# Even/odd token order inside each 128-row block, with woven moving operands in the column-major projections, and zero-padded rotary keys in the first attention

A Trainium2 kernel in Tile, reviewed for correctness before it was run.

## The reference

~~~python
import math
import jax, jax.numpy as jnp
from jax import lax
import numpy as np
D_MODEL = 2048
BATCH = 1
SEQ = 256
DEPTH = 2
N_A_LAYERS = DEPTH // 2
N_B_LAYERS = DEPTH - N_A_LAYERS
MLA_HEADS = 16
Q_LORA = 512
KV_LORA = 512
QK_NOPE = 128
QK_ROPE = 64
V_HEAD = 128
ROPE_THETA = 10000.0
ATTN_Q_BLOCK = 128
MOBA_HEADS = 16
MOBA_HEAD = D_MODEL // MOBA_HEADS
MOBA_BLOCK = 256
MOBA_TOPK = 3
MOBA_Q_CHUNK = 32
REL_BUCKETS = 32
REL_MAX_DIST = 128
D_FF = 5632
CONV_WIDTH = 3
EPS = 1e-6
NEG = -1e30
kernel_name = 'hybrid_mla_moba_yoco'
def rms_norm(x, g):
    xf = x.astype(jnp.float32)
    y = xf * lax.rsqrt(jnp.mean(xf * xf, axis=-1, keepdims=True) + EPS)
    return (y * g.astype(jnp.float32)).astype(x.dtype)
def rope(x, pos):
    half = x.shape[-1] // 2
    inv = ROPE_THETA ** (-jnp.arange(half, dtype=jnp.float32) / half)
    ang = (pos.astype(jnp.float32)[..., None] * inv)[:, :, None, :]
    cos, sin = jnp.cos(ang), jnp.sin(ang)
    x1 = x[..., :half].astype(jnp.float32)
    x2 = x[..., half:].astype(jnp.float32)
    return jnp.concatenate([x1 * cos - x2 * sin, x1 * sin + x2 * cos], axis=-1).astype(x.dtype)
def rel_bucket(dist):
    n = jnp.maximum(dist, 0)
    max_exact = REL_BUCKETS // 2
    nf = jnp.maximum(n, 1).astype(jnp.float32)
    large = max_exact + (jnp.log(nf / max_exact) / math.log(REL_MAX_DIST / max_exact)
                         * (REL_BUCKETS - max_exact)).astype(jnp.int32)
    large = jnp.minimum(large, REL_BUCKETS - 1)
    return jnp.where(n < max_exact, n, large)
def causal_dense_attention(q, k, v, scale):
    B, S, H, Dq = q.shape
    nq = S // ATTN_Q_BLOCK
    qb = q.reshape(B, nq, ATTN_Q_BLOCK, H, Dq).transpose(1, 0, 2, 3, 4)
    k_idx = jnp.arange(S)
    def one_block(args):
        i, qblk = args
        logits = jnp.einsum('bqhd,bkhd->bhqk', qblk, k).astype(jnp.float32) * scale
        q_idx = i * ATTN_Q_BLOCK + jnp.arange(ATTN_Q_BLOCK)
        mask = k_idx[None, :] <= q_idx[:, None]
        logits = jnp.where(mask[None, None], logits, NEG)
        p = jax.nn.softmax(logits, axis=-1).astype(v.dtype)
        return jnp.einsum('bhqk,bkhd->bqhd', p, v)
    out = lax.map(one_block, (jnp.arange(nq), qb))
    return out.transpose(1, 0, 2, 3, 4).reshape(B, S, H, v.shape[-1])
def mla_mixer(xn, pos, w_in, q_norm_g, w_q_up, kv_norm_g, w_kv_up, w_o):
    B, S, _ = xn.shape
    h = xn @ w_in
    c_q, c_kv, k_r = jnp.split(h, [Q_LORA, Q_LORA + KV_LORA], axis=-1)
    q = (rms_norm(c_q, q_norm_g) @ w_q_up).reshape(B, S, MLA_HEADS, QK_NOPE + QK_ROPE)
    q = jnp.concatenate([q[..., :QK_NOPE], rope(q[..., QK_NOPE:], pos)], axis=-1)
    kv = (rms_norm(c_kv, kv_norm_g) @ w_kv_up).reshape(B, S, MLA_HEADS, QK_NOPE + V_HEAD)
    k_nope, v = kv[..., :QK_NOPE], kv[..., QK_NOPE:]
    k_r = rope(k_r[:, :, None, :], pos)
    k = jnp.concatenate([k_nope, jnp.broadcast_to(k_r, (B, S, MLA_HEADS, QK_ROPE))], axis=-1)
    o = causal_dense_attention(q, k, v, (QK_NOPE + QK_ROPE) ** -0.5)
    return o.reshape(B, S, MLA_HEADS * V_HEAD) @ w_o
def shared_moba_kv(h, pos, kv_norm_g, w_kv):
    B, S, _ = h.shape
    kv = rms_norm(h, kv_norm_g) @ w_kv
    k, v = jnp.split(kv, 2, axis=-1)
    nb = -(-S // MOBA_BLOCK)
    pad = nb * MOBA_BLOCK - S
    k = jnp.pad(k, ((0, 0), (0, pad), (0, 0))).reshape(B, nb, MOBA_BLOCK, MOBA_HEADS, MOBA_HEAD)
    v = jnp.pad(v, ((0, 0), (0, pad), (0, 0))).reshape(B, nb, MOBA_BLOCK, MOBA_HEADS, MOBA_HEAD)
    k_mean = jnp.mean(k.astype(jnp.float32), axis=2).astype(k.dtype)
    pos_kb = jnp.pad(pos, ((0, 0), (0, pad))).reshape(B, nb, MOBA_BLOCK)
    return k, v, k_mean, pos_kb
def moba_attention_seq(q, kb, vb, kmean, pos_q, pos_kb, bias_hb):
    S, H, Dk = q.shape
    NB = kb.shape[0]
    topk = min(MOBA_TOPK, NB)
    scale = Dk ** -0.5
    nchunk = S // MOBA_Q_CHUNK
    qc = q.reshape(nchunk, MOBA_Q_CHUNK, H, Dk)
    pc = pos_q.reshape(nchunk, MOBA_Q_CHUNK)
    kbT = kb.transpose(2, 0, 1, 3)
    vbT = vb.transpose(2, 0, 1, 3)
    head_ix = jnp.arange(H)
    blk_ix = jnp.arange(NB)
    def one_chunk(args):
        c, qq, pq = args
        t = c * MOBA_Q_CHUNK + jnp.arange(MOBA_Q_CHUNK)
        own = (c * MOBA_Q_CHUNK) // MOBA_BLOCK
        gate = jnp.einsum('qhd,nhd->qhn', qq, kmean).astype(jnp.float32)
        gate = jnp.where((blk_ix < own)[None, None, :], gate, -jnp.inf)
        _, sel = lax.top_k(gate, topk)
        valid = sel < own
        k_sel = kbT[head_ix[None, :, None], sel]
        v_sel = vbT[head_ix[None, :, None], sel]
        p_sel = pos_kb[sel]
        s_sel = jnp.einsum('qhd,qhnld->qhnl', qq, k_sel).astype(jnp.float32) * scale
        s_sel = s_sel + bias_hb[head_ix[None, :, None, None], rel_bucket(pq[:, None, None, None] - p_sel)]
        s_sel = jnp.where(valid[..., None], s_sel, NEG)
        k_own = lax.dynamic_index_in_dim(kb, own, 0, keepdims=False)
        v_own = lax.dynamic_index_in_dim(vb, own, 0, keepdims=False)
        p_own = lax.dynamic_index_in_dim(pos_kb, own, 0, keepdims=False)
        s_own = jnp.einsum('qhd,lhd->qhl', qq, k_own).astype(jnp.float32) * scale
        s_own = s_own + bias_hb[head_ix[None, :, None], rel_bucket(pq[:, None, None] - p_own[None, None, :])]
        causal = (own * MOBA_BLOCK + jnp.arange(MOBA_BLOCK))[None, :] <= t[:, None]
        s_own = jnp.where(causal[:, None, :], s_own, NEG)
        logits = jnp.concatenate([s_sel.reshape(MOBA_Q_CHUNK, H, topk * MOBA_BLOCK), s_own], axis=-1)
        p = jax.nn.softmax(logits, axis=-1).astype(vb.dtype)
        p_s = p[..., :topk * MOBA_BLOCK].reshape(MOBA_Q_CHUNK, H, topk, MOBA_BLOCK)
        p_o = p[..., topk * MOBA_BLOCK:]
        return (jnp.einsum('qhnl,qhnld->qhd', p_s, v_sel)
                + jnp.einsum('qhl,lhd->qhd', p_o, v_own))
    out = lax.map(one_chunk, (jnp.arange(nchunk), qc, pc))
    return out.reshape(S, H, vb.shape[-1])
def moba_mixer(xn, pos, w_q, w_o, rel_bias, kb, vb, kmean, pos_kb):
    B, S, _ = xn.shape
    q = (xn @ w_q).reshape(B, S, MOBA_HEADS, MOBA_HEAD)
    o = jax.vmap(moba_attention_seq, in_axes=(0, 0, 0, 0, 0, 0, None))(
        q, kb, vb, kmean, pos, pos_kb, rel_bias.T)
    return o.reshape(B, S, MOBA_HEADS * MOBA_HEAD) @ w_o
def conv_glu_ffn(xn, w_in, conv_w, conv_b, w_out):
    S = xn.shape[1]
    h = xn @ w_in
    hp = jnp.pad(h, ((0, 0), (CONV_WIDTH - 1, 0), (0, 0)))
    h = sum(hp[:, j:j + S] * conv_w[j] for j in range(CONV_WIDTH)) + conv_b
    gate, up = jnp.split(h, 2, axis=-1)
    return (jax.nn.gelu(gate, approximate=True) * up) @ w_out
def setup_inputs(seed: int = 0) -> dict:
    key = jax.random.key(seed)
    ks = jax.random.split(key, 20)
    f32 = jnp.float32
    def w(k, shape, fan_in):
        return jax.random.normal(k, shape, f32) * (fan_in ** -0.5)
    def gain(k, shape):
        return 1.0 + 0.02 * jax.random.normal(k, shape, f32)
    x = jax.random.normal(ks[0], (BATCH, SEQ, D_MODEL), f32)
    offs = jax.random.randint(ks[1], (BATCH, 1), 0, 1024, dtype=jnp.int32)
    positions = jnp.arange(SEQ, dtype=jnp.int32)[None, :] + offs
    return {
        'x': x,
        'positions': positions,
        'norm_gains': gain(ks[2], (DEPTH, 4, D_MODEL)),
        'a_w_in': w(ks[3], (N_A_LAYERS, D_MODEL, Q_LORA + KV_LORA + QK_ROPE), D_MODEL),
        'a_q_norm': gain(ks[4], (N_A_LAYERS, Q_LORA)),
        'a_w_q_up': w(ks[5], (N_A_LAYERS, Q_LORA, MLA_HEADS * (QK_NOPE + QK_ROPE)), Q_LORA),
        'a_kv_norm': gain(ks[6], (N_A_LAYERS, KV_LORA)),
        'a_w_kv_up': w(ks[7], (N_A_LAYERS, KV_LORA, MLA_HEADS * (QK_NOPE + V_HEAD)), KV_LORA),
        'a_w_o': w(ks[8], (N_A_LAYERS, MLA_HEADS * V_HEAD, D_MODEL), MLA_HEADS * V_HEAD),
        'b_kv_norm': gain(ks[9], (D_MODEL,)),
        'b_w_kv': w(ks[10], (D_MODEL, 2 * MOBA_HEADS * MOBA_HEAD), D_MODEL),
        'b_w_q': w(ks[11], (N_B_LAYERS, D_MODEL, MOBA_HEADS * MOBA_HEAD), D_MODEL),
        'b_w_o': w(ks[12], (N_B_LAYERS, MOBA_HEADS * MOBA_HEAD, D_MODEL), MOBA_HEADS * MOBA_HEAD),
        'rel_bias': 0.1 * jax.random.normal(ks[13], (REL_BUCKETS, MOBA_HEADS), f32),
        'ffn_w_in': w(ks[14], (DEPTH, D_MODEL, 2 * D_FF), D_MODEL),
        'ffn_conv_w': w(ks[15], (DEPTH, CONV_WIDTH, 2 * D_FF), CONV_WIDTH),
        'ffn_conv_b': 0.02 * jax.random.normal(ks[16], (DEPTH, 2 * D_FF), f32),
        'ffn_w_out': w(ks[17], (DEPTH, D_FF, D_MODEL), D_FF),
    }
def reference(x, positions, norm_gains, a_w_in, a_q_norm, a_w_q_up, a_kv_norm, a_w_kv_up, a_w_o,
              b_kv_norm, b_w_kv, b_w_q, b_w_o, rel_bias, ffn_w_in, ffn_conv_w, ffn_conv_b, ffn_w_out):
    h = x
    shared = None
    for layer in range(DEPTH):
        g = norm_gains[layer]
        if layer == N_A_LAYERS:
            shared = shared_moba_kv(h, positions, b_kv_norm, b_w_kv)
        xn = rms_norm(h, g[0])
        if layer < N_A_LAYERS:
            mix = mla_mixer(xn, positions, a_w_in[layer], a_q_norm[layer], a_w_q_up[layer],
                            a_kv_norm[layer], a_w_kv_up[layer], a_w_o[layer])
        else:
            j = layer - N_A_LAYERS
            kb, vb, kmean, pos_kb = shared
            mix = moba_mixer(xn, positions, b_w_q[j], b_w_o[j], rel_bias, kb, vb, kmean, pos_kb)
        h = h + rms_norm(mix, g[1])
        f = conv_glu_ffn(rms_norm(h, g[2]), ffn_w_in[layer], ffn_conv_w[layer],
                         ffn_conv_b[layer], ffn_w_out[layer])
        h = h + rms_norm(f, g[3])
    return h
_drawn_inputs = setup_inputs
def setup_inputs(seed=0):
    import zlib
    import numpy as np
    out = dict(_drawn_inputs(seed))
    spreads = {}
    factors = {'a_q_norm': 3.634, 'b_kv_norm': 4.584}
    for name, (base, spread) in spreads.items():
        noise = np.random.default_rng([zlib.crc32(name.encode()), seed]).standard_normal(out[name].shape)
        drawn = base * np.exp(spread * noise) if base else spread * noise
        out[name] = __import__('jax').numpy.asarray(drawn.astype(out[name].dtype))
    for name, factor in factors.items():
        out[name] = (out[name] * factor).astype(out[name].dtype)
    return out
~~~

## The kernel before

This version passed the check below.

Parts that the change does not touch are left out, as marked.

~~~python
import math
from contextlib import ExitStack
import numpy as np
import concourse.bass as bass
import concourse.tile as tile
from concourse import mybir
from concourse._compat import with_exitstack
from concourse.masks import make_identity
F32 = mybir.dt.float32
F32R = mybir.dt.float32r
BF16 = mybir.dt.bfloat16
I32 = mybir.dt.int32
AF = mybir.ActivationFunctionType
OP = mybir.AluOpType
AX = mybir.AxisListType
P = 128
S = 256
D = 2048
KB = D // P
H = 16
NOPE, ROPE, VH, HD = 128, 64, 128, 128
LORA = 512
LKB = LORA // P
FF = 5632
NF = FF // P
EPS = 1e-6
NEG = -1e30
BUCKETS, MAXD = 32, 128
NK = 384
WT = 1024
WARM0, WARM1 = 10, 6
def _consts():
    half = ROPE // 2
    inv = (np.float32(10000.0) ** (-np.arange(half, dtype=np.float32) / np.float32(half))).astype(np.float32)
    ex = BUCKETS // 2
    thr = [-3e38] + [float(b) for b in range(1, ex)]
    thr += [float(math.ceil(ex * (MAXD / ex) ** ((b - ex) / (BUCKETS - ex)) - 1e-9)) for b in range(ex, BUCKETS)]
    q = np.arange(P)[:, None]
    k = np.arange(P)[None, :]
    diag = np.where(k <= q, 0.0, NEG).astype(np.float32)
    mask = np.concatenate([diag, np.zeros((P, P), np.float32), diag], axis=1)
    c = np.zeros((P, NK + half + 1), np.float32)
    c[:, :NK] = mask
    c[:, NK:NK + half] = inv[None, :]
    c[:, NK + half] = np.tile(np.array(thr, np.float32), P // BUCKETS)
    return c
@with_exitstack
def hybrid(ctx: ExitStack, tc: tile.TileContext, a: dict, out: bass.AP):
    nc = tc.nc
    cst = ctx.enter_context(tc.tile_pool(name="cst", bufs=1))
    big = ctx.enter_context(tc.tile_pool(name="big", bufs=30))
    wp = ctx.enter_context(tc.tile_pool(name="wp", bufs=3))
    tmp = ctx.enter_context(tc.tile_pool(name="tmp", bufs=2))
    psum = ctx.enter_context(tc.tile_pool(name="psum", bufs=8, space=bass.MemoryType.PSUM))
    ctx.enter_context(tc.manual_schedule())
    uid = [0]
    def nm(s):
        uid[0] += 1
        return f"{s}_{uid[0]}"
    def bank():
        return psum.tile([P, 512], F32, tag="ps", name=nm("ps"))
    def slot(dt, s):
        return big.tile([P, WT], dt, tag="big", name=nm(s))
    def by_k(t):
        return t.rearrange("p (k t) -> p k t", t=S)
    def by_t(t):
        return t.rearrange("p (t d) -> p t d", t=2)
    def t1(shape, dt, tag, bufs=2):
        return tmp.tile(shape, dt, tag=tag, bufs=bufs, name=nm(tag))
    def k2():
        return t1([P, 512], F32, "k2", 8)
    def split_hi(hi, src, g=None):
        nc.scalar.activation(hi, src, AF.Copy, scale=1.0 if g is None else g)
    def split_lo(lo, src, hi, g=None):
        if g is None:
            nc.vector.tensor_tensor(lo, src, hi.bitcast(F32), op=OP.subtract)
        else:
            nc.vector.scalar_tensor_tensor(lo, src, g, hi.bitcast(F32), op0=OP.mult, op1=OP.subtract)
    def split(hi, lo, src, g=None):
        split_hi(hi, src, g)
        split_lo(lo, src, hi, g)
    def parts(n, s):
        hi = [by_k(slot(F32R, s + "h")) for _ in range(n // 4)]
        lo = [by_k(slot(F32R, s + "l")) for _ in range(n // 4)]
        return (lambda kb: hi[kb // 4][:, kb % 4]), (lambda kb: lo[kb // 4][:, kb % 4])
    def pairs(n, s):
        xs = [slot(F32R, s).rearrange("p (k v t) -> p k v t", k=2, v=2) for _ in range(n // 2)]
        return (lambda kb: xs[kb // 2][:, kb % 2, 0]), (lambda kb: xs[kb // 2][:, kb % 2, 1]), xs
    gcol = cst.tile([P, 5 * KB + 2 * LKB], F32, name="gcol")
# ... lines 90 to 132 left out
    def load_to(i):
        while len(raws) <= min(i, len(plan) - 1):
            _, src, n, _ = plan[len(raws)]
            raw = wp.tile([P, WT], F32, tag="raw", bufs=4, name=nm("raw"))
# ... lines 137 to 144 left out
    def prepare_to(end):
        ahead = range(len(tiles), min(end, len(plan)))
        for i in ahead:
            load_to(i)
            hi = wp.tile([P, WT], F32R, tag="whi", bufs=3, name=nm("whi"))
            lo = wp.tile([P, WT], F32R, tag="wlo", bufs=3, name=nm("wlo"))
# ... lines 151 to 169 left out
    h = cst.tile([P, 2, D], F32, name="h")
# ... lines 171 to 174 left out
    def split_x_hi(kb):
        split_hi(x0[0](kb), x_raw(kb), gain(G_A, kb))
    def split_x_lo(kb):
        split_lo(x0[1](kb), x_raw(kb), x0[0](kb), gain(G_A, kb))
    def split_x(kb):
        split_x_hi(kb)
# ... lines 181 to 188 left out
    epst = cst.tile([P, 1], F32, name="epst")
    nc.vector.memset(epst, EPS)
    zero = cst.tile([P, 512], BF16, name="zero")
    nc.vector.memset(zero, 0.0)
    ident = cst.tile([P, P], F32, name="ident")
    make_identity(nc, ident)
    ones = cst.tile([P, P], F32, name="ones")
    nc.gpsimd.memset(ones, 1.0)
    con = cst.tile([P, NK + ROPE // 2 + 1], F32, name="con")
    mask = con[:, :NK]
    posc_i = cst.tile([P, 2], I32, name="posc_i")
    rel = cst.tile([P, 2, H], F32, name="rel")
    nc.gpsimd.memset(rel, 0.0)
    def load_small():
        nc.sync.dma_start(con, a["consts"])
        nc.sync.dma_start(posc_i, a["positions"].rearrange("o (t p) -> p (o t)", p=P))
        for kg in range(4):
            nc.gpsimd.dma_start(rel[kg * 32:(kg + 1) * 32, 0], a["rel_bias"])
            nc.gpsimd.dma_start(rel[kg * 32 + 1:(kg + 1) * 32, 1], a["rel_bias"][:BUCKETS - 1])
    def keep_warm(n):
        ps = bank()
        for _ in range(n):
            nc.tensor.matmul(ps, zero[:, :P], zero, start=True, stop=True)
    def sqrt_ready():
        junk = t1([P, 1], F32, "tot", 4)
# ... lines 214 to 225 left out
    def square_sum(src, acc):
        junk = k2()
        nc.scalar.activation(junk[:, :src.shape[-1]], src, AF.Square, accum_out=acc)
    def transpose_pair(src, ps):
        for j in range(2):
            for t in range(2):
                nc.tensor.transpose(ps[:, j * S + t * P:j * S + (t + 1) * P], src[:, t, j * P:(j + 1) * P], ident)
    def split_pair(ps, kb, pr, goff):
        def pieces():
            if goff is None:
                xs = pr[2][kb // 2]
                yield xs[:, :, 0], xs[:, :, 1], by_k(ps), None
            else:
                for j in range(2):
                    yield pr[0](kb + j), pr[1](kb + j), ps[:, j * S:(j + 1) * S], gain(goff, kb + j)
        return (lambda: [split_hi(hi, src, g) for hi, _, src, g in pieces()]), (lambda: [split_lo(lo, src, hi, g) for hi, lo, src, g in pieces()])
    def diag_rows(r):
        dg = k2()[:, :S]
        for t in range(2):
            nc.vector.tensor_scalar(dg[:, t * P:(t + 1) * P], ident, r[:, t:t + 1], None, op0=OP.mult)
        return dg
    def bcast_rows(dg):
        ps = bank()
        nc.tensor.matmul(ps[:, :S], ones, dg, start=True, stop=True)
        rb = t1([P, 2, S], F32, "rb", 1)
        for j in range(2):
            defer(0, "v1", lambda j=j: nc.vector.tensor_copy(rb[:, j], ps[:, :S]))
        return rb
    def mode_b(pss, w, x, kb, kn):
        ops = [(w[0], x[0](kb)), (w[1], x[0](kb)), (w[0], x[1](kb))]
        for o, (wt, xt) in enumerate(ops):
            for i in range(8):
                nc.tensor.matmul(pss[i // 2][:, (i % 2) * S:(i % 2 + 1) * S], wt[:, i * P:(i + 1) * P], xt,
                                 start=kb == 0 and o == 0 and i % 2 == 0, stop=kb == kn - 1 and o == 2, skip_group_check=True)
    def mode_a(pss, w, offs, cn, x, k0, kn, ts=(0, 1)):
        wh, wl = (t[:, :2 * cn].rearrange("p (a c b) -> p c b a", a=2, c=2) for t in w)
        for t in ts:
            for j, cs in enumerate(offs):
                kb = k0 + j
                xh = x[0](kb)[:, t * P:(t + 1) * P]
                xl = x[1](kb)[:, t * P:(t + 1) * P]
                for o, (xt, wt) in enumerate(((xh, wh), (xh, wl), (xl, wh))):
                    for i, c in enumerate(cs):
                        nc.tensor.matmul(pss[t][i][:, :cn], xt, wt[:, c], start=kb == 0 and o == 0, stop=kb == kn - 1 and o == 2)
    HALVES, EACH = [(0, 1)], [(0,), (1,)]
    def group_b(key, x, kn, step=None):
# ... lines 272 to 275 left out
            mode_b(pss, weights(*key, kb), x, kb, kn)
        return pss
    def group_p(key, x, kn, step=None):
        pss = None
        for kp in range(kn // 2):
            if step is not None:
                step(kp)
            w = weights(*key, kp)
            if pss is None:
                pss = [bank() for _ in range(4)]
            for j in range(2):
                kb = kp * 2 + j
                both = x[2][kp][:, j].rearrange("p v t -> p (v t)")
                def high():
                    for i in range(4):
                        nc.tensor.matmul(pss[i], w[0][:, (j * 4 + i) * P:(j * 4 + i + 1) * P], both, start=kb == 0, stop=kb == kn - 1, skip_group_check=True)
                def low():
                    for i in range(4):
                        nc.tensor.matmul(pss[i][:, :S], w[1][:, (j * 4 + i) * P:(j * 4 + i + 1) * P], x[0](kb), start=False, stop=False, skip_group_check=True)
                for f in (high, low) if kb == 0 else (low, high):
                    f()
        return pss
    def group_a(key, x, kn, step=None):
        pss = None
        for kb in range(kn):
            if step is not None:
                step(kb)
            w = weights(*key, kb)
            if pss is None:
                pss = [[bank() for _ in range(2)] for _ in range(2)]
            mode_a(pss, w, HALVES, 512, x, kb, kn)
        return pss
    def out_proj(wname, kn, x, gi, early, step=None):
        ssq = t1([P, 2, 3], F32, "ssqm", 2)
        mg, gr = {}, {}
        def load_g(ci):
            gr[ci] = k2()
            nc.gpsimd.dma_start(gr[ci], a["grow"][gi, ci].partition_broadcast(P))
        def gained(pt, ci, ts=(0, 1)):
            if ci not in mg:
                mg[ci] = by_t(slot(F32, "mg"))
            for t in ts:
                nc.vector.tensor_tensor(mg[ci][:, t], pt[t], gr[ci], op=OP.mult)
        def evac(pt, ci):
            defer(0, "v0", lambda: gained(pt, ci))
            for t in range(2):
                defer(0, "s0", lambda t=t: square_sum(pt[t], ssq[:, t, ci:ci + 1]))
        part = t1([P, 2], F32, "part", 2)
        last = t1([P, 2], F32, "last", 2)
        def partial():
            nc.vector.tensor_reduce(part, ssq, axis=AX.X, op=OP.add)
            nc.vector.tensor_scalar(part, part, 1.0 / D, EPS, op0=OP.mult, op1=OP.add)
        def step_a(kb):
            if step is not None:
# ... lines 330 to 336 left out
        for ci in range(2, 4):
            pss = [[bank()] for _ in range(2)]
            for kp in range(nt):
                if ci == 2 and kp < 2:
                    evac([pa[t][kp] for t in range(2)], kp)
                if kp == 2:
                    load_g(ci)
                    if ci == 3:
                        evac([pb[t][0] for t in range(2)], 2)
                        defer(0, "s0", sqrt_ready)
                        defer(1, "v1", partial)
                if ci == 2 or kp < nt - 3:
                    mode_a(pss, weights(wname + "_b", ci - 2, kp), EACH, 512, x, kp * 2, kn)
# ... lines 350 to 367 left out
    UN = 256
    def residual(mr, c0, c1, ts=(0, 1)):
        mg, rs = mr[:2]
        c, o = c0 // 512, c0 % 512
        for t in ts:
            nc.vector.scalar_tensor_tensor(h[:, t, c0:c1], mg[c][:, t, o:o + c1 - c0], rs[:, t:t + 1], h[:, t, c0:c1], op0=OP.mult, op1=OP.add)
    def residual_early(mr):
        for c in range(2):
            residual(mr, c * 512, (c + 1) * 512, [0])
    def norm_T_group(mr, key, goff, step=None, fill=None):
# ... lines 378 to 392 left out
        sq_at = {2: 0, 3: 1, 5: 2, 6: 3, 8: 4, 9: 5, 10: 6, 11: 7}
        st = {}
        def stp(kb):
            if kb in tr_at:
                hi, lo = unit_T(tr_at[kb])
                defer(0, "s0", hi)
                defer(0, "v1", lo)
            if kb in res_at:
                u = res_at[kb]
                defer(0, "v1", lambda: residual(mr, u * UN, (u + 1) * UN, [1] if u < 4 else [0, 1]))
            if kb == 0:
                defer(0, "v1", mr[2])
            if kb in sq_at:
                c, t = divmod(sq_at[kb], 2)
                defer(0, "s1", lambda: square_sum(h[:, t, c * 512:(c + 1) * 512], ssq[:, t, c:c + 1]))
            if kb == 12:
                defer(0, "v1", lambda: st.update(r=rstd_of(ssq, D, "rx")))
                defer(1, "v0", lambda: st.update(dg=diag_rows(st["r"])))
            if kb == 14:
                st["rb"] = bcast_rows(st["dg"])
            if step is not None:
                step(kb)
        pss = group_b(key, x, KB, stp)
        return x, st, pss
    def ffn(l, mr, gx, gi, extra=None):
        cw = t1([P, 2 * NF, 4], F32, "cw", 1)
        nc.gpsimd.dma_start(cw, a["conv"][l])
        x, st, pss = norm_T_group(mr, ("w_ffn_in0", l), gx)
        g = parts(NF, "g")
        def halves(f):
            for q in range(2):
                yield cw[:, q * NF + f], slice(q * S, (q + 1) * S)
        def act(f, evac):
            hs, ac = k2(), k2()
            ga, au = ac[:, :S], ac[:, S:]
            def taps(q):
                wc, sl = list(halves(f))[q]
                hq, aq = hs[:, sl], ac[:, sl]
                nc.vector.scalar_tensor_tensor(aq[:, 1:], hq[:, :S - 1], wc[:, 1:2], aq[:, 1:], op0=OP.mult, op1=OP.add)
                nc.vector.scalar_tensor_tensor(aq[:, 2:], hq[:, :S - 2], wc[:, 0:1], aq[:, 2:], op0=OP.mult, op1=OP.add)
            evac(hs)
            defer(1, "s0", lambda: [nc.scalar.activation(ac[:, sl], hs[:, sl], AF.Identity, bias=wc[:, 3:4], scale=wc[:, 2:3]) for wc, sl in halves(f)])
            defer(1, "v1", lambda: taps(0))
            defer(2, "v0", lambda: taps(1))
            defer(2, "s0", lambda: nc.scalar.activation(ga, ga, AF.Gelu_apprx_tanh))
            defer(3, "v0", lambda: nc.vector.tensor_tensor(ga, ga, au, op=OP.mult))
            defer(3, "s0", lambda: split_hi(g[0](f), ga))
            defer(3, "v1", lambda: split_lo(g[1](f), ga, g[0](f)))
        def rb2():
            return st["rb"].rearrange("p a b -> p (a b)")
        def evac_first(ps):
            return lambda hs: defer(1, "v0", lambda: nc.vector.tensor_tensor(hs, ps, rb2(), op=OP.mult))
        def evac_pair(pss):
            def f(hs):
                cross = k2()
                for q in range(2):
                    sl = slice(q * S, (q + 1) * S)
                    defer(0, "s0", lambda q=q, sl=sl: nc.scalar.activation(cross[:, sl], pss[q][:, S:], AF.Copy))
                    defer(0, "v1", lambda q=q, sl=sl: nc.vector.tensor_tensor(hs[:, sl], pss[q][:, :S], cross[:, sl], op=OP.add))
                defer(1, "v0", lambda: nc.vector.tensor_tensor(hs, hs, rb2(), op=OP.mult))
            return f
        def step_first(kp, prev=pss):
# ... lines 455 to 468 left out
    def rope_tables():
        half = ROPE // 2
        def small():
            return t1([P, 2, half], F32, "rt", 4)
        posc = cst.tile([P, 2], F32, name="posc")
        nc.vector.tensor_copy(posc, posc_i)
        cs = cst.tile([P, 2, 2, 2, half], F32, name="cs")
        ang, kf, neg, ca = small(), small(), small(), small()
        for t in range(2):
            nc.vector.tensor_scalar(ang[:, t], con[:, NK:NK + half], posc[:, t:t + 1], None, op0=OP.mult)
        big_c = 12582912.0
        nc.vector.tensor_scalar(kf, ang, 1.0 / (2 * math.pi), big_c, op0=OP.mult, op1=OP.add)
        nc.vector.tensor_scalar(kf, kf, big_c, None, op0=OP.subtract)
        c1 = 6.28125
        c2 = math.floor((2 * math.pi - c1) * 2 ** 20) / 2 ** 20
        c3 = float(np.float32(2 * math.pi - c1 - c2))
        for c in (c1, c2, c3):
            nc.vector.scalar_tensor_tensor(ang, kf, -c, ang, op0=OP.mult, op1=OP.add)
        lim = 3.1415925
        nc.vector.tensor_scalar(ang, ang, lim, -lim, op0=OP.min, op1=OP.max)
        nc.vector.tensor_scalar(neg, ang, -1.0, None, op0=OP.mult)
        nc.vector.tensor_tensor(ca, ang, neg, op=OP.max)
        nc.vector.tensor_scalar(ca, ca, -1.0, math.pi / 2, op0=OP.mult, op1=OP.add)
        for j in range(2):
            nc.scalar.activation(cs[:, :, 0, j], ca, AF.Sin)
        nc.scalar.activation(cs[:, :, 1, 0], neg, AF.Sin)
        nc.scalar.activation(cs[:, :, 1, 1], ang, AF.Sin)
        return cs
    def rope_rows(dst, src, t, cs, nh):
        half = ROPE // 2
        s4 = src.rearrange("p (n j e) -> p n j e", j=2, e=half)
        d4 = dst.rearrange("p (n j e) -> p n j e", j=2, e=half)
        sw = k2()
        w4 = sw[:, :nh * ROPE].rearrange("p (n j e) -> p n j e", j=2, e=half)
        for j in range(2):
            nc.vector.tensor_tensor(w4[:, :, j], s4[:, :, 1 - j], cs[:, t, 1, j][:, None, :].to_broadcast([P, nh, half]), op=OP.mult)
            nc.vector.tensor_tensor(d4[:, :, j], s4[:, :, j], cs[:, t, 0, j][:, None, :].to_broadcast([P, nh, half]), op=OP.mult)
        nc.vector.tensor_tensor(dst, dst, sw[:, :nh * ROPE], op=OP.add)
    def bias_tables():
        pos_i = k2().bitcast(I32)[:, :S]
        nc.gpsimd.dma_start(pos_i, a["positions"][0].partition_broadcast(P))
        posf = cst.tile([P, S], F32, name="posf")
        nc.vector.tensor_copy(posf, pos_i)
        pk = cst.tile([P, S // 4], F32, name="pk")
        pv = posf.rearrange("p (k g) -> p k g", g=4)
        thr = con[:, NK + ROPE // 2:NK + ROPE // 2 + 1]
        for kg in range(4):
            sl = slice(kg * 32, (kg + 1) * 32)
# ... lines 517 to 519 left out
        tab = cst.tile([P, 3, 4, H], BF16, name="tab")
# ... lines 521 to 532 left out
    def bias_steps(tabs, kc):
        posf, pk, _ = tabs
        q0 = 0 if kc < 4 else P
        st = big.tile([P, 8, S], BF16, tag="big", name=nm("step"))
# ... lines 537 to 539 left out
        return st
    def bias_sums(tabs, st, kc):
        tab = tabs[2]
        out = []
# ... lines 544 to 551 left out
    def bias_evac(bias, sums):
        for ps, col in sums:
            pv3 = ps.rearrange("p (k h) -> p h k", h=H)
            for hh in range(H // 2):
                nc.vector.tensor_tensor(bias[hh][:, :, col:col + 32], pv3[:, hh * 2:(hh + 1) * 2],
                                        mask[:, None, col:col + 32].to_broadcast([P, 2, 32]), op=OP.add)
    def attend_scores(ps, q, k, first, last):
        nc.tensor.matmul(ps[:, :P], q[:, :P], k[:, :P], start=first, stop=last, skip_group_check=True)
        nc.tensor.matmul(ps[:, P:NK], q[:, P:], k, start=False, stop=last, skip_group_check=True)
    SEG = [(0, P), (P, NK)]
# ... lines 562 to 629 left out
    def layer_a(x):
# ... lines 631 to 638 left out
        for kb in range(KB):
            if kb == 0:
                defer(0, "s0", lambda: split_x_hi(1))
                defer(0, "v1", lambda: split_x_lo(1))
            elif kb < KB - 1:
                split_x(kb + 1)
# ... lines 645 to 658 left out
        def latent_scale(la, ssq):
            rq = rstd_of(ssq, LORA, "rl")
            for t in range(2):
                nc.vector.tensor_scalar(la[:, t], la[:, t], rq[:, t:t + 1], None, op0=OP.mult)
        def latent_T(la, goff):
            pr = parts(LKB, "lat")
            for k0 in range(0, LKB, 2):
                ps = bank()
                transpose_pair(la[:, :, k0 * P:(k0 + 2) * P], ps)
                hi, lo = split_pair(ps, k0, pr, goff)
                defer(0, "s0", hi)
                defer(0, "v1", lo)
            return pr
        ssk = t1([P, 2, 2], F32, "ssql2", 1)
# ... lines 673 to 675 left out
        def kv_rows(t, pss=pss):
            for j, (c0, c1) in enumerate(kvs):
                if t == 0:
                    nc.scalar.activation(lat[1][:, 0, c0:c1], pss[0][j][:, :c1 - c0], AF.Copy, scale=r[:, 0:1])
                else:
                    nc.vector.tensor_scalar(lat[1][:, 1, c0:c1], pss[1][j][:, :c1 - c0], r[:, 1:2], None, op0=OP.mult)
            nc.vector.tensor_scalar(krr[:, t], pss[t][1][:, 224:288], r[:, t:t + 1], None, op0=OP.mult)
        def kv_squares(t):
            for j, (c0, c1) in enumerate(kvs):
                square_sum(lat[1][:, t, c0:c1], ssk[:, t, j:j + 1])
        st = {}
        pss = [[bank()] for _ in range(2)]
        for kp in range(KB // 2):
            if kp == 0:
                defer(0, "s0", lambda: kv_rows(0))
                defer(0, "v1", lambda: kv_rows(1))
                defer(1, "s0", lambda: kv_squares(0))
                defer(2, "s0", lambda: kv_squares(1))
                defer(3, "v0", lambda: latent_scale(lat[1], ssk))
            if kp == 4:
                st["ckv"] = latent_T(lat[1], G_CKV)
            if kp == 5:
                defer(0, "v1", lambda: st.update(cs=rope_tables()))
            w = weights("w_a_in_q", kp)
            mode_a(pss, w, EACH, 512, x, kp * 2, KB)
        cs, ckv = st["cs"], st["ckv"]
        def q_rows(pss=pss):
            nc.scalar.activation(lat[0][:, 0], pss[0][0], AF.Copy, scale=r[:, 0:1])
            nc.vector.tensor_scalar(lat[0][:, 1], pss[1][0], r[:, 1:2], None, op0=OP.mult)
        defer(0, "s0", sqrt_ready)
        defer(0, "v0", q_rows)
        for t in range(2):
            defer(1, "s0", lambda t=t: square_sum(lat[0][:, t], ssq[:, t, 0:1]))
        defer(2, "v0", lambda: latent_scale(lat[0], ssq))
        krT = cst.tile([P, S], F32, name="krT")
        qrT = [by_k(slot(F32, "qrT")) for _ in range(2)]
        qT = [by_k(slot(F32, "qT")) for _ in range(4)]
        kT = [by_k(slot(F32, "kT")) for _ in range(4)]
        def kr_rows():
            st["kr"] = t1([P, 2, 2, ROPE], F32, "kr", 1)
            for t in range(2):
                kr = st["kr"][:, t]
                rope_rows(kr[:, 0], krr[:, t], t, cs, 1)
                nc.vector.tensor_copy(kr[:, 1], kr[:, 0])
        def kr_T():
            ps = bank()
            for t in range(2):
                nc.tensor.transpose(ps[:, t * P:(t + 1) * P], st["kr"][:, t].rearrange("p a b -> p (a b)"), ident)
            defer(0, "s0", lambda: nc.scalar.activation(krT, ps[:, :S], AF.Copy))
        def put(dst, j, ps):
            d = dst[j // 2][:, (j % 2) * 2:(j % 2) * 2 + 2]
            if j % 2:
                defer(0, "s0", lambda: nc.scalar.activation(d, by_k(ps), AF.Copy))
            else:
                defer(0, "v0", lambda: nc.vector.tensor_copy(d, by_k(ps)))
        def step_k0(kb):
            if kb == 1:
                defer(0, "v1", kr_rows)
            if kb == 3:
                st["cq"] = latent_T(lat[0], G_CQ)
                kr_T()
        k0 = group_b(("w_k_nope", 0), ckv, LKB, step_k0)
        cq = st["cq"]
        def putter(dst, c, pss):
            def f(kb):
                for j in range(2 * kb, 2 * kb + 2) if kb < 2 else ():
                    put(dst, c * 4 + j, pss[j])
            return f
        k1 = group_b(("w_k_nope", 1), ckv, LKB, putter(kT, 0, k0))
        pq = group_a(("w_q_rope",), cq, LKB, putter(kT, 1, k1))
        qs = [by_t(slot(F32, "qs")) for _ in range(2)]
        qr = [by_t(slot(F32, "qr")) for _ in range(2)]
        def rope_part(i):
            c, t = divmod(i, 2)
            defer(0, "v1", lambda: rope_rows(qr[c][:, t], qs[c][:, t], t, cs, 8))
        def step_q0(kb):
            if kb == 0:
                for c in range(2):
                    defer(0, "s0", lambda c=c: nc.scalar.activation(qs[c][:, 0], pq[0][c], AF.Copy))
                    defer(0, "v0", lambda c=c: nc.vector.tensor_copy(qs[c][:, 1], pq[1][c]))
            if kb in (1, 3):
                rope_part(kb // 2)
        q0 = group_b(("w_q_nope", 0), cq, LKB, step_q0)
        put_q0 = putter(qT, 0, q0)
        def rope_T(c):
            for pr in range(0, 4, 2):
                ps = bank()
                transpose_pair(qr[c][:, :, pr * P:(pr + 2) * P], ps)
                defer(0, "s0", lambda ps=ps, pr=pr: nc.scalar.activation(qrT[c][:, pr:pr + 2], by_k(ps), AF.Copy))
        def scores(ps, i):
            b = (i % 2) * ROPE
            attend_scores(ps, qT[i // 4][:, i % 4], kT[i // 4][:, i % 4], True, False)
            qr_i = qrT[i // 8][:, (i // 2) % 4]
            attend_scores(ps, qr_i[b:b + ROPE], krT[b:b + ROPE], False, True)
        def run_v0(step, put_v):
            def stp(kb):
                put_q0(kb)
                if kb in (0, 2):
                    rope_part(2 + kb // 2)
                step(kb)
            v0 = group_a(("w_v", 0), ckv, LKB, stp)
            return lambda kb: put_v(v0, 0, kb)
        def run_q1(step, put_v):
            def stp(kb):
                if kb < 2:
                    rope_T(kb)
                step(kb)
            return putter(qT, 1, group_b(("w_q_nope", 1), cq, LKB, stp))
        def run_v1(step, put_v):
            v1 = group_a(("w_v", 1), ckv, LKB, step)
            return lambda kb: put_v(v1, 1, kb)
        groups = [(run_v0, LKB), (run_q1, LKB), (run_v1, LKB)]
        return attention(scores, lambda i: mask, (NOPE + ROPE) ** -0.5, groups, None, "a_w_o", 0)
    def layer_b(mr, tabs, steps0):
        first = {}
        bias = [slot(F32, "bias").rearrange("p (h k) -> p h k", h=2) for _ in range(H // 2)]
        def fill():
            first["sums"] = bias_sums(tabs, steps0, 0)
        x, st, k0 = norm_T_group(mr, ("w_bk0",), None, lambda kb: defer(0, "v1", lambda: bias_evac(bias, first["sums"])) if kb == 1 else None, fill)
        r = st["r"]
        qT = [by_k(slot(F32, "qT")) for _ in range(4)]
        kT = [by_k(slot(F32, "kT")) for _ in range(4)]
        live = {}
        def put(dst, j, ps):
            defer(0, "v0", lambda: nc.vector.tensor_tensor(dst[j // 2][:, (j % 2) * 2:(j % 2) * 2 + 2], by_k(ps), st["rb"], op=OP.mult))
        def put_pair(dst, j, pss):
            cross, both = k2(), dst[j // 2][:, (j % 2) * 2:(j % 2) * 2 + 2]
            for q in range(2):
                sl = slice(q * S, (q + 1) * S)
                defer(0, "s0", lambda q=q, sl=sl: nc.scalar.activation(cross[:, sl], pss[q][:, S:], AF.Copy))
                defer(0, "v1", lambda q=q, sl=sl: nc.vector.tensor_tensor(cross[:, sl], pss[q][:, :S], cross[:, sl], op=OP.add))
            defer(1, "v0", lambda: nc.vector.tensor_tensor(both, by_k(cross), st["rb"], op=OP.mult))
        def put_first(kb):
            if kb < 4:
                put(kT, kb, k0[kb])
        def put_group(dst, g, pss):
            def f(kb):
                if kb < 2:
                    put_pair(dst, g * 2 + kb, pss[2 * kb:2 * kb + 2])
            return f
        prev, now = put_first, 0
        for name, dst, m, g0 in (("w_bk1", kT, 2, 2), ("w_bq", qT, 4, 0)):
            for c in range(m):
                def step(kp, prev=prev, now=now):
                    prev(kp)
                    for kc, at in enumerate((4, 6, 12, 20, 28, 36, 44), 1):
                        if now + kp == at - 4:
                            live[kc] = bias_steps(tabs, kc)
                        if now + kp == at:
                            live[kc] = bias_sums(tabs, live[kc], kc)
                            defer(0, "v1", lambda kc=kc: bias_evac(bias, live.pop(kc)))
                prev = put_group(dst, g0 + c, group_p((name, c), x, KB, step))
                now += KB // 2
        def scores(ps, i):
            attend_scores(ps, qT[i // 4][:, i % 4], kT[i // 4][:, i % 4], True, True)
        def run_v0(step, put_v):
            def stp(kb):
                prev(kb)
                step(kb)
            v0 = group_a(("w_bv", 0), x, KB, stp)
            return lambda kb: put_v(v0, 0, kb)
        def run_v1(step, put_v):
            v1 = group_a(("w_bv", 1), x, KB, step)
            return lambda kb: put_v(v1, 1, kb)
        return attention(scores, lambda i: bias[i // 2][:, i % 2, :NK], HD ** -0.5, [(run_v0, KB), (run_v1, KB)], r, "b_w_o", 2)
    def finish_early(mr):
        for c in range(4):
            residual(mr, c * 512, (c + 1) * 512, [0])
            if c % 2:
                sl = slice((c - 1) * 512, (c + 1) * 512)
                nc.sync.dma_start(out[:P, sl], h[:, 0, sl])
    def finish(mr):
        mg, rs, last_gain = mr
        y = k2()
        sl = slice(1024, 1536)
        nc.scalar.activation(y, mg[2][:, 1], AF.Copy, scale=rs[:, 1:2])
        nc.gpsimd.tensor_tensor(h[:, 1, sl], h[:, 1, sl], y, op=OP.add)
        for c0, c1 in ((0, 256), (256, 512), (512, 1024), (1024, 1536), (1536, D)):
            if c0 == 1536:
# ... lines 855 to 858 left out
    tab0 = {}
    def prepare(i, kb):
        if kb == 6 and i == 15:
            defer(0, "v1", lambda: tab0.update(tabs=bias_tables()))
    def prepare_steps():
        tab0["steps"] = bias_steps(tab0["tabs"], 0)
    mr = layer_a(x0)
    mr = ffn(0, mr, G_F0, 1, prepare)
    prepare_steps()
    mr = layer_b(mr, tab0["tabs"], tab0["steps"])
    mr = ffn(1, mr, G_F1, 3)
    finish(mr)
def _pack(i):
    f = {k: np.asarray(v) for k, v in i.items()}
    c = np.ascontiguousarray
    def tiles(w, cn):
        k, n = w.shape
        m = WT // cn
        return c(w.reshape(k // (m * P), m, P, n // cn, cn).transpose(3, 0, 2, 1, 4)).reshape(n // cn, k // (m * P), P, WT)
    def woven(w):
        return c(np.moveaxis(w.reshape(*w.shape[:-1], 2, w.shape[-1] // 4, 2), -1, -3)).reshape(w.shape)
    def outw(n, w):
        o[n + "_a"] = woven(tiles(w[:, :1024], 1024)[0])
        o[n + "_b"] = woven(tiles(w[:, 1024:], 512))
    x = f["x"][0]
    o = {"x": c(x), "positions": c(f["positions"]), "rel_bias": c(f["rel_bias"])}
    o["xT"] = c(x.T.reshape(4, 4, P, S).transpose(0, 2, 1, 3)).reshape(4, P, WT)
    ng = f["norm_gains"]
    vec = [ng[0, 0], ng[0, 2], f["b_kv_norm"], ng[1, 0], ng[1, 2], f["a_q_norm"][0], f["a_kv_norm"][0]]
    o["gcol"] = c(np.concatenate([v.reshape(-1, P).T for v in vec], axis=1))
    o["grow"] = c(np.stack([ng[0, 1], ng[0, 3], ng[1, 1], ng[1, 3]]).reshape(4, 4, 512))
    wi = f["a_w_in"][0]
    o["w_a_in_q"] = woven(tiles(wi[:, :LORA], LORA)[0])
    o["w_a_in_kv"] = woven(wi[:, LORA:].reshape(KB, P, 576))
    qu = f["a_w_q_up"][0].reshape(LORA, H, NOPE + ROPE)
    o["w_q_nope"] = tiles(qu[:, :, :NOPE].reshape(LORA, H * NOPE), WT)
    o["w_q_rope"] = woven(tiles(qu[:, :, NOPE:].reshape(LORA, H * ROPE), WT)[0])
    ku = f["a_w_kv_up"][0].reshape(LORA, H, NOPE + VH)
    o["w_k_nope"] = tiles(ku[:, :, :NOPE].reshape(LORA, H * NOPE), WT)
    o["w_v"] = woven(tiles(ku[:, :, NOPE:].reshape(LORA, H * VH), WT))
    outw("a_w_o", f["a_w_o"][0])
    o["w_bk0"] = tiles(f["b_w_kv"][:, :WT], WT)[0]
    o["w_bk1"] = tiles(f["b_w_kv"][:, WT:D], 512)
    o["w_bv"] = woven(tiles(f["b_w_kv"][:, D:], WT))
    o["w_bq"] = tiles(f["b_w_q"][0], 512)
    outw("b_w_o", f["b_w_o"][0])
    fi = f["ffn_w_in"].reshape(2, D, 2, NF, P).transpose(0, 1, 3, 2, 4).reshape(2, D, 2 * FF)
    o["w_ffn_in0"] = np.stack([tiles(fi[l, :, :WT], WT)[0] for l in range(2)])
    o["w_ffn_in1"] = np.stack([tiles(fi[l, :, WT:], 512) for l in range(2)])
    cv = np.concatenate([f["ffn_conv_w"], f["ffn_conv_b"][:, None]], axis=1)
    o["conv"] = c(cv.reshape(2, 4, 2, NF, P).transpose(0, 4, 2, 3, 1).reshape(2, P, 2 * NF, 4))
    for l in range(2):
        outw(f"w_ffn_out{l}", f["ffn_w_out"][l])
    o["consts"] = _consts()
    return o
def build(arrays):
    import concourse.bacc as bacc
    nc = bacc.Bacc("TRN2", target_bir_lowering=False, num_devices=1)
    aps = {n: nc.dram_tensor(f"in_{n}", v.shape, mybir.dt.from_np(v.dtype), kind="ExternalInput").ap() for n, v in arrays.items()}
    out = nc.dram_tensor("out_0", (S, D), F32, kind="ExternalOutput").ap()
    with tile.TileContext(nc) as tc:
        hybrid(tc, aps, out)
    return nc
def kernel(**inputs):
    from concourse.bass_utils import run_bass_kernel_spmd
    arrays = _pack(inputs)
    nc = build(arrays)
    r = run_bass_kernel_spmd(nc, [{f"in_{n}": v for n, v in arrays.items()}], core_ids=[0])
    return r.results[0]["out_0"].reshape(1, S, D)
~~~

## The change

Tokens of each 128-row block are stored with the even ones first and the odd ones after, so that a strided view (`woven`) of any activation streams through the PE in natural order in element pairs, as the weights in `mode_a` already do. Row-shaped data, masks, positions and the final output follow the stored order. Results that leave `mode_b` or `group_p` in natural order are put back into stored order when they are evacuated, or, in the FFN, after the convolution taps. The rotary part of the scores now contracts over all 128 partitions, against a key tile whose unused half is zero.

~~~diff
--- before.py
+++ after.py
@@ -28,17 +28,18 @@
 BUCKETS, MAXD = 32, 128
 NK = 384
 WT = 1024
 WARM0, WARM1 = 10, 6
+ORDER = np.arange(P).reshape(P // 2, 2).T.reshape(P)
 def _consts():
     half = ROPE // 2
     inv = (np.float32(10000.0) ** (-np.arange(half, dtype=np.float32) / np.float32(half))).astype(np.float32)
     ex = BUCKETS // 2
     thr = [-3e38] + [float(b) for b in range(1, ex)]
     thr += [float(math.ceil(ex * (MAXD / ex) ** ((b - ex) / (BUCKETS - ex)) - 1e-9)) for b in range(ex, BUCKETS)]
     q = np.arange(P)[:, None]
     k = np.arange(P)[None, :]
-    diag = np.where(k <= q, 0.0, NEG).astype(np.float32)
+    diag = np.where(k <= q, 0.0, NEG).astype(np.float32)[ORDER][:, ORDER]
     mask = np.concatenate([diag, np.zeros((P, P), np.float32), diag], axis=1)
     c = np.zeros((P, NK + half + 1), np.float32)
     c[:, :NK] = mask
     c[:, NK:NK + half] = inv[None, :]
@@ -64,8 +65,12 @@
     def by_k(t):
         return t.rearrange("p (k t) -> p k t", t=S)
     def by_t(t):
         return t.rearrange("p (t d) -> p t d", t=2)
+    def woven(v):
+        return v.rearrange("p (t a b) -> p t b a", a=2, b=P // 2)
+    def rows(v):
+        return v.rearrange("p (t b a) -> p t b a", a=2, b=P // 2)
     def t1(shape, dt, tag, bufs=2):
         return tmp.tile(shape, dt, tag=tag, bufs=bufs, name=nm(tag))
     def k2():
         return t1([P, 512], F32, "k2", 8)
@@ -245,15 +250,16 @@
             nc.vector.tensor_scalar(dg[:, t * P:(t + 1) * P], ident, r[:, t:t + 1], None, op0=OP.mult)
         return dg
     def bcast_rows(dg):
         ps = bank()
-        nc.tensor.matmul(ps[:, :S], ones, dg, start=True, stop=True)
+        nc.tensor.matmul(ps[:, :S], ones, woven(dg), start=True, stop=True)
         rb = t1([P, 2, S], F32, "rb", 1)
         for j in range(2):
             defer(0, "v1", lambda j=j: nc.vector.tensor_copy(rb[:, j], ps[:, :S]))
         return rb
     def mode_b(pss, w, x, kb, kn):
-        ops = [(w[0], x[0](kb)), (w[1], x[0](kb)), (w[0], x[1](kb))]
+        xh, xl = woven(x[0](kb)), woven(x[1](kb))
+        ops = [(w[0], xh), (w[1], xh), (w[0], xl)]
         for o, (wt, xt) in enumerate(ops):
             for i in range(8):
                 nc.tensor.matmul(pss[i // 2][:, (i % 2) * S:(i % 2 + 1) * S], wt[:, i * P:(i + 1) * P], xt,
                                  start=kb == 0 and o == 0 and i % 2 == 0, stop=kb == kn - 1 and o == 2, skip_group_check=True)
@@ -284,15 +290,15 @@
             if pss is None:
                 pss = [bank() for _ in range(4)]
             for j in range(2):
                 kb = kp * 2 + j
-                both = x[2][kp][:, j].rearrange("p v t -> p (v t)")
+                both = woven(x[2][kp][:, j].rearrange("p v t -> p (v t)"))
                 def high():
                     for i in range(4):
                         nc.tensor.matmul(pss[i], w[0][:, (j * 4 + i) * P:(j * 4 + i + 1) * P], both, start=kb == 0, stop=kb == kn - 1, skip_group_check=True)
                 def low():
                     for i in range(4):
-                        nc.tensor.matmul(pss[i][:, :S], w[1][:, (j * 4 + i) * P:(j * 4 + i + 1) * P], x[0](kb), start=False, stop=False, skip_group_check=True)
+                        nc.tensor.matmul(pss[i][:, :S], w[1][:, (j * 4 + i) * P:(j * 4 + i + 1) * P], woven(x[0](kb)), start=False, stop=False, skip_group_check=True)
                 for f in (high, low) if kb == 0 else (low, high):
                     f()
         return pss
     def group_a(key, x, kn, step=None):
@@ -434,11 +440,11 @@
             defer(1, "s0", lambda: [nc.scalar.activation(ac[:, sl], hs[:, sl], AF.Identity, bias=wc[:, 3:4], scale=wc[:, 2:3]) for wc, sl in halves(f)])
             defer(1, "v1", lambda: taps(0))
             defer(2, "v0", lambda: taps(1))
             defer(2, "s0", lambda: nc.scalar.activation(ga, ga, AF.Gelu_apprx_tanh))
-            defer(3, "v0", lambda: nc.vector.tensor_tensor(ga, ga, au, op=OP.mult))
-            defer(3, "s0", lambda: split_hi(g[0](f), ga))
-            defer(3, "v1", lambda: split_lo(g[1](f), ga, g[0](f)))
+            defer(3, "v0", lambda: nc.vector.tensor_tensor(woven(hs[:, :S]), rows(ga), rows(au), op=OP.mult))
+            defer(3, "s0", lambda: split_hi(g[0](f), hs[:, :S]))
+            defer(3, "v1", lambda: split_lo(g[1](f), hs[:, :S], g[0](f)))
         def rb2():
             return st["rb"].rearrange("p a b -> p (a b)")
         def evac_first(ps):
             return lambda hs: defer(1, "v0", lambda: nc.vector.tensor_tensor(hs, ps, rb2(), op=OP.mult))
@@ -706,9 +712,10 @@
         defer(0, "v0", q_rows)
         for t in range(2):
             defer(1, "s0", lambda t=t: square_sum(lat[0][:, t], ssq[:, t, 0:1]))
         defer(2, "v0", lambda: latent_scale(lat[0], ssq))
-        krT = cst.tile([P, S], F32, name="krT")
+        krT = by_k(slot(F32, "krT"))
+        nc.gpsimd.memset(krT[:, :2], 0.0)
         qrT = [by_k(slot(F32, "qrT")) for _ in range(2)]
         qT = [by_k(slot(F32, "qT")) for _ in range(4)]
         kT = [by_k(slot(F32, "kT")) for _ in range(4)]
         def kr_rows():
@@ -720,15 +727,17 @@
         def kr_T():
             ps = bank()
             for t in range(2):
                 nc.tensor.transpose(ps[:, t * P:(t + 1) * P], st["kr"][:, t].rearrange("p a b -> p (a b)"), ident)
-            defer(0, "s0", lambda: nc.scalar.activation(krT, ps[:, :S], AF.Copy))
+            for j in range(2):
+                rows = slice(j * ROPE, (j + 1) * ROPE)
+                defer(0, "s0", lambda j=j, rows=rows: nc.scalar.activation(krT[rows, j], ps[rows, :S], AF.Copy))
         def put(dst, j, ps):
-            d = dst[j // 2][:, (j % 2) * 2:(j % 2) * 2 + 2]
+            d = woven(dst[j // 2][:, (j % 2) * 2:(j % 2) * 2 + 2].rearrange("p k t -> p (k t)"))
             if j % 2:
-                defer(0, "s0", lambda: nc.scalar.activation(d, by_k(ps), AF.Copy))
+                defer(0, "s0", lambda: nc.scalar.activation(d, rows(ps), AF.Copy))
             else:
-                defer(0, "v0", lambda: nc.vector.tensor_copy(d, by_k(ps)))
+                defer(0, "v0", lambda: nc.vector.tensor_copy(d, rows(ps)))
         def step_k0(kb):
             if kb == 1:
                 defer(0, "v1", kr_rows)
             if kb == 3:
@@ -762,12 +771,10 @@
                 ps = bank()
                 transpose_pair(qr[c][:, :, pr * P:(pr + 2) * P], ps)
                 defer(0, "s0", lambda ps=ps, pr=pr: nc.scalar.activation(qrT[c][:, pr:pr + 2], by_k(ps), AF.Copy))
         def scores(ps, i):
-            b = (i % 2) * ROPE
             attend_scores(ps, qT[i // 4][:, i % 4], kT[i // 4][:, i % 4], True, False)
-            qr_i = qrT[i // 8][:, (i // 2) % 4]
-            attend_scores(ps, qr_i[b:b + ROPE], krT[b:b + ROPE], False, True)
+            attend_scores(ps, qrT[i // 8][:, (i // 2) % 4], krT[:, i % 2], False, True)
         def run_v0(step, put_v):
             def stp(kb):
                 put_q0(kb)
                 if kb in (0, 2):
@@ -795,17 +802,21 @@
         r = st["r"]
         qT = [by_k(slot(F32, "qT")) for _ in range(4)]
         kT = [by_k(slot(F32, "kT")) for _ in range(4)]
         live = {}
+        def heads(dst, j):
+            return woven(dst[j // 2][:, (j % 2) * 2:(j % 2) * 2 + 2].rearrange("p k t -> p (k t)"))
+        def rb2():
+            return rows(st["rb"].rearrange("p a b -> p (a b)"))
         def put(dst, j, ps):
-            defer(0, "v0", lambda: nc.vector.tensor_tensor(dst[j // 2][:, (j % 2) * 2:(j % 2) * 2 + 2], by_k(ps), st["rb"], op=OP.mult))
+            defer(0, "v0", lambda: nc.vector.tensor_tensor(heads(dst, j), rows(ps), rb2(), op=OP.mult))
         def put_pair(dst, j, pss):
-            cross, both = k2(), dst[j // 2][:, (j % 2) * 2:(j % 2) * 2 + 2]
+            cross = k2()
             for q in range(2):
                 sl = slice(q * S, (q + 1) * S)
                 defer(0, "s0", lambda q=q, sl=sl: nc.scalar.activation(cross[:, sl], pss[q][:, S:], AF.Copy))
                 defer(0, "v1", lambda q=q, sl=sl: nc.vector.tensor_tensor(cross[:, sl], pss[q][:, :S], cross[:, sl], op=OP.add))
-            defer(1, "v0", lambda: nc.vector.tensor_tensor(both, by_k(cross), st["rb"], op=OP.mult))
+            defer(1, "v0", lambda: nc.vector.tensor_tensor(heads(dst, j), rows(cross), rb2(), op=OP.mult))
         def put_first(kb):
             if kb < 4:
                 put(kT, kb, k0[kb])
         def put_group(dst, g, pss):
@@ -867,8 +878,10 @@
     prepare_steps()
     mr = layer_b(mr, tab0["tabs"], tab0["steps"])
     mr = ffn(1, mr, G_F1, 3)
     finish(mr)
+def _rows():
+    return np.concatenate([t * P + ORDER for t in range(S // P)])
 def _pack(i):
     f = {k: np.asarray(v) for k, v in i.items()}
     c = np.ascontiguousarray
     def tiles(w, cn):
@@ -879,10 +892,10 @@
         return c(np.moveaxis(w.reshape(*w.shape[:-1], 2, w.shape[-1] // 4, 2), -1, -3)).reshape(w.shape)
     def outw(n, w):
         o[n + "_a"] = woven(tiles(w[:, :1024], 1024)[0])
         o[n + "_b"] = woven(tiles(w[:, 1024:], 512))
-    x = f["x"][0]
-    o = {"x": c(x), "positions": c(f["positions"]), "rel_bias": c(f["rel_bias"])}
+    x = f["x"][0][_rows()]
+    o = {"x": c(x), "positions": c(f["positions"][:, _rows()]), "rel_bias": c(f["rel_bias"])}
     o["xT"] = c(x.T.reshape(4, 4, P, S).transpose(0, 2, 1, 3)).reshape(4, P, WT)
     ng = f["norm_gains"]
     vec = [ng[0, 0], ng[0, 2], f["b_kv_norm"], ng[1, 0], ng[1, 2], f["a_q_norm"][0], f["a_kv_norm"][0]]
     o["gcol"] = c(np.concatenate([v.reshape(-1, P).T for v in vec], axis=1))
@@ -923,5 +936,7 @@
     from concourse.bass_utils import run_bass_kernel_spmd
     arrays = _pack(inputs)
     nc = build(arrays)
     r = run_bass_kernel_spmd(nc, [{f"in_{n}": v for n, v in arrays.items()}], core_ids=[0])
-    return r.results[0]["out_0"].reshape(1, S, D)
+    out = np.empty((1, S, D), np.float32)
+    out[0, _rows()] = r.results[0]["out_0"]
+    return out
~~~

## The check

The check is the build for the chip, then a run in the instruction-level simulator with its race detector on. The run must end, and the outputs must be finite and agree with the reference within bounds. The ways it can end:

A. it passes
B. a data race: two accesses to the same memory (SBUF, PSUM or DRAM) that nothing orders, a PSUM bank conflict among them
C. a semaphore race: a wait that different increments can meet, or an increment or clear that is not ordered with a wait and can change what the wait sees
D. deadlock or hang: instructions wait on each other for ever, whether the build finds the cycle, the simulator stops, or the run times out
E. NaN or inf turns up in an output or on the way
F. wrong values: finite, but they differ from the reference by more than the check allows
G. a read of memory that was never written or still holds another tile's data, or an access out of bounds
H. the build refuses the kernel: no space, an operand or instruction that the hardware rules do not allow, or a check of the builder such as low-precision accumulation
I. the chip stops the program with an error

## The review, before the run

**Permutation algebra, the largest risk.** `ORDER` is [0,2,…,126,1,3,…,127], so stored index a*64+b holds token 2b+a. `woven` walks (t, b, a) at address t*128+a*64+b and so yields natural order. `rows` walks t*128+2b+a, which is plain natural order. A copy from `rows(...)` to `woven(...)` therefore turns natural order into stored order.

Paths traced:
- Host: `x`, `xT` (built from the permuted `x`) and `positions` share `_rows()`. The result is scattered back by `out[0, _rows()] = ...`, the right inverse.
- `mode_a` uses `x[0](kb)[:, t * P:(t + 1) * P]` as stationary. Its output rows are stored order, matching `h`, `r`, `lat`, v and `cs` (through `posc_i`).
- `bcast_rows` with `woven(dg)` gives `rb` in natural order. Its visible users are the FFN `rb2` and layer B's `put`/`put_pair`, which multiply natural-order data.
- FFN: `hs` is natural, so the taps `hq[:, :S - 1]` and `hq[:, :S - 2]` see true neighbours across all 256 tokens. The product goes to `woven(hs[:, :S])`, so `g` is stored order for `out_proj`.
- `group_p`: `both` is 512 wide, so t=4. Columns 0–255 are the hi part in natural order and 256–511 the lo part. `low` adds the natural hi part on `[:, :S]`. The halves still line up.
- kT and qT are written through `woven`, so stored order. qrT and krT come from transposes of stored rows. Query rows and key columns agree, and the mask is `[ORDER][:, ORDER]`. The permutation stays inside each 128 block, so the block-causal segments hold.
- Bias: `posf` and `pk` both come from the permuted positions, and the mask slice is added at the same column.

**krT.** Slot 0 holds keys on partitions 0–63 and zero on 64–127; slot 1 is the reverse. `krT[:, i % 2]` selects the half that `b = (i % 2) * ROPE` selected before. `memset(krT[:, :2], 0.0)` covers everything read; planes 2 and 3 are never read. The Pool memset and each of the two ACT writes touch the same bytes of one tile, and the PE reads touch those bytes too, so Tile orders the memset before the ACT writes and these before the PE reads. The local `rows` slice in `kr_T` shadows the helper only there; `put` still sees the function.

**Slots in `big` (30).** krT adds one. Around the second query group: ckv 2, cq 2, kT 4, qT 4, qr 2, qrT 2, krT 1, v 2–4, plus a few output slots, about 25. Layer B already needs more: bias 8, x 8, kT 4, qT 4, v 4. At the memset, no more than about 16 slots are in use.

**Slots in `k2` (8).** `hs` now lives to stage 3 instead of stage 2. If acts start on consecutive steps, three overlap with hs and ac each: at most 6. With pairs, two acts plus one `cross` stay at 5 or fewer, and two gain rows plus a square junk still fit in 8. The overwrite of `hs` at stage 3 follows `taps(0)`, `taps(1)` and the Identity activation in program order.

**Shapes and legality.** Woven operands have three free dims: [2,64,2] or [4,64,2]. That fits the three-dim patterns of `tensor_tensor` given in the Trainium skill's page on DVE scalar operands and state. A matmul whose moving view has more dims than its output already exists (`wt[:, c]` into `[:, :cn]`). Outputs stay contiguous, at most 512 fp32, one bank. PSUM start flags and banks are untouched. The fp32 `woven(dg)` moving operand is new, but it only has strides.

**Numerics.** The zero half adds exact zeros to finite values. The hi/lo split is unchanged.

**Least trusted.** The omitted attention body: a use of `rb` there, or another column-order assumption, would give wrong values. `rb` has one buffer and belongs to the norm group, which makes such a use unlikely. Next comes the three-free-dim view on matmul and activation.

Chances: A 86%, B 1%, C 1%, D 3%, E 1%, F 4%, G 1%, H 3%, I 0%.

Forecast: A.

## The result

The version passed the check. It also gave the right result on a Trainium2 chip.

## Which parts matter

Each of these was run through the same check:

- the change without its part at lines 288 to 440 (from `both = x[2][kp][:, j].rearrange("p v t -> p (v t)")`) of the kernel before: gave wrong values ("output 0 (1, 256, 2048): relative error 1.042e+00 (under 2e-2 is asked for); farthest at (0, 196, 1466): -7.356764793395996 for 4.146074295043945")
- the change without its part at lines 710 to 730 (from `krT = cst.tile([P, S], F32, name="krT")`) of the kernel before: was refused by the build ("IndexError: too many indices for AP: access pattern is 1-dimensional, but 2 were indexed /   line 614, in <lambda>: todo = [[lambda: sc(0)], [lambda: sc(1)], [lambda: tr(0), lambda: sc(2)], [lambda: pv(0), lambda: tr(1), lambda: sc(3)]] /   line 592, in sc: scores(ps, i)")

## Why

The reordering holds because what leaves stored order meets only token-order data until it is put back.

**The permutation.** `ORDER` puts token 2b+a at stored index a*64+b inside each 128 block. `woven` walks an address range in the order (b, a), so it delivers stored data in token order. `rows` walks token-order data plainly under the same shape. A copy from `rows(...)` into `woven(...)` is therefore the return to stored order. On the host, `_rows()` permutes `x` and `positions` on the way in, and `out[0, _rows()] = ...` scatters the result back.

**Where token order is required.** The convolution taps read neighbours: `hq[:, :S - 1]` and `hq[:, :S - 2]`. They are right only if `hs` is in token order. `mode_b` and `group_p` give that by streaming woven operands, and `bcast_rows` gives the row scale `rb` in the same order through `woven(dg)`. After the taps, `nc.vector.tensor_tensor(woven(hs[:, :S]), rows(ga), rows(au), op=OP.mult)` puts `g` back in stored order, so `mode_a` in the output projection yields rows that match `h`.

One run bears on this. With the part at lines 288 to 440 left out, the output had a relative error of 1.042e+00, against a limit of 2e-2. By the code, `group_p` then emits stored-order columns. The taps shift them by the wrong neighbour, the token-order `rb` scales the wrong columns, and layer B's `rows(cross)` to `woven` copy permutes them a second time. The groups that come from `mode_b` stay in token order up to `g`. The run removes these pieces together, so it does not say how much of the error each one causes.

**Where stored order is required.** Score columns, score rows and values all come in stored order. The mask matches through `[ORDER][:, ORDER]`. The permutation never leaves a 128 block, so the `[diag, zeros, diag]` layout still describes causality. A mask left in token order would let tokens see their future; that is not run.

**The zero-padded key.** `kr_T` writes partitions 0–63 of slot 0 and 64–127 of slot 1. The scores now contract `qrT`, which holds two heads on its two halves, over all 128 partitions against `krT[:, i % 2]`. Only the zeros from `nc.gpsimd.memset(krT[:, :2], 0.0)` keep the other head's query out. The memset stands in code before the deferred ACT writes, and those before the score matmuls. Each step touches bytes of the tile that the step before it wrote, so Tile orders them, and the race detector reported nothing. Without the memset, the score matmuls would read halves that this tile never wrote; that is not run.

With the part at lines 710 to 730 left out, the build stopped with "IndexError: too many indices for AP: access pattern is 1-dimensional, but 2 were indexed". The old two-dimensional `krT` loses a dimension under `krT[:, i % 2]`, and `attend_scores` then indexes `k[:, :P]`. This shows only that tile shape and use belong together. It says nothing about the zeros or about the reordering in `put`.

**Buffer reuse.** `hs` is now written again at stage 3. By the stage numbers this follows the Identity activation and `taps(0)` at stage 1 and `taps(1)` at stage 2, which read the old contents. The extra `big` slot and the longer life of `hs` in `k2` fitted, since the build found no deadlock.

**Not settled.** The peak slot counts are not measured, and the lines left out of the listing, among them the body of `attention`, are covered only by the pass itself.

## On a chip

The version gave the right result on a Trainium2 chip, so correctness there is shown for that run. Nothing shown tells whether the woven operands or the full-height rotary matmul change the speed. The Trainium skill's SBUF page says that accesses which change 16-byte line each time can cost bandwidth, so the time of these strided reads has to be measured.

## The review in hindsight

The forecast was right. The step that decided it was reducing the change to one rule, "A copy from `rows(...)` to `woven(...)` therefore turns natural order into stored order", and then following each tensor to its reader. That included two places that cannot tolerate a mix: the convolution taps and the masked scores. The run with lines 288 to 440 left out shows that the reorderings in `group_p` and before `g` cannot be dropped together; it does not test the mask.

The review also checked that `rb` changes order together with its users. That is easy to miss, because the change to `bcast_rows` sits far from the FFN and from layer B.

Two points are weaker than they read. The slot figures ("about 25" for `big`, "at most 6" for `k2`) are estimates made without the omitted attention and output code. The pass shows that the 30 and 8 slots were enough, not that the figures are exact. The krT paragraph rightly says that the selected half is the one selected before, but leaves unsaid what the zeros guard: each `qrT` plane holds two heads, and with keys in both halves the other head's rotary scores would be added.

## What to carry to other kernels

When a kernel stores an axis in a permuted order, list every tensor with that axis, mark it stored or natural, and check each place where two meet: elementwise scales, masks, shifted reads, contractions and host input and output. Shifted reads such as convolution taps need true neighbours; with the group of reorderings around them left out, the run above missed by a relative error near one, far beyond the bound. When a tile gains a dimension, change its allocation, its writes and its indexing together: here the old tile under the new index was refused by the build.
